# A change to a kernel

A Trainium2 kernel in raw Bass for eight cores. Each change is traced through the code before it is run; then its result is given, and at the end why.

## The inputs

From the reference program:

~~~python
D_MODEL = 1024
BATCH = 4
SEQ = 8192
DEPTH = 1
CHUNK = 64
MIX_WIDTH = D_MODEL
CONV_WIDTH = MIX_WIDTH // 2
CONV_GROUPS = 8
CONV_K = 3
GMLP_WIDTH = MIX_WIDTH - CONV_WIDTH
GMLP_HEADS = 8
GMLP_HEAD_DIM = GMLP_WIDTH // GMLP_HEADS
GMLP_BLOCK = 128
D_FF = 4 * D_MODEL
IN_PROJ = 3 * CONV_WIDTH + 2 * GMLP_WIDTH
EPS = 1e-6
kernel_name = "hybrid_conv_gmlp_parallel_block"
def setup_inputs(seed: int = 0) -> dict:
    key = jax.random.key(seed)
    ks = jax.random.split(key, 16)
    f32 = jnp.float32
    nrm = lambda k, shape, scale: (jax.random.normal(k, shape, f32) * scale)
    return {
        "x": jax.random.normal(ks[0], (BATCH, SEQ, D_MODEL), f32),
        "norm1_g": 1.0 + nrm(ks[1], (DEPTH, D_MODEL), 0.02),
        "w_in": nrm(ks[2], (DEPTH, D_MODEL, IN_PROJ), D_MODEL ** -0.5),
        "conv_w": nrm(ks[3], (DEPTH, CONV_WIDTH, CONV_K), CONV_K ** -0.5),
        "gmlp_ln_g": 1.0 + nrm(ks[4], (DEPTH, GMLP_WIDTH), 0.02),
        "gmlp_ln_b": nrm(ks[5], (DEPTH, GMLP_WIDTH), 0.02),
        "gmlp_ws": nrm(ks[6], (DEPTH, GMLP_HEADS, GMLP_BLOCK, GMLP_BLOCK), GMLP_BLOCK ** -0.5),
        "gmlp_bs": 1.0 + nrm(ks[7], (DEPTH, GMLP_HEADS, GMLP_BLOCK), 0.02),
        "out_norm_conv_g": 1.0 + nrm(ks[8], (DEPTH, CONV_WIDTH), 0.02),
        "out_norm_gmlp_g": 1.0 + nrm(ks[9], (DEPTH, GMLP_WIDTH), 0.02),
        "w_out": nrm(ks[10], (DEPTH, MIX_WIDTH, D_MODEL), MIX_WIDTH ** -0.5),
        "norm2_g": 1.0 + nrm(ks[11], (DEPTH, D_MODEL), 0.02),
        "w_up": nrm(ks[12], (DEPTH, D_MODEL, D_FF), D_MODEL ** -0.5),
        "w_down": nrm(ks[13], (DEPTH, D_FF, D_MODEL), D_FF ** -0.5),
        "final_g": 1.0 + nrm(ks[14], (D_MODEL,), 0.02),
    }
~~~

## The kernel

This version passes the check below. Parts that the changes do not touch are left out, as marked.

~~~python
import contextlib
import numpy as np
import concourse.bass as bass
import concourse.mybir as mybir
from concourse.bass_utils import run_bass_kernel_spmd
F32 = mybir.dt.float32
BF16 = mybir.dt.bfloat16
ALU = mybir.AluOpType
AF = mybir.ActivationFunctionType
NCORES = 8
D = 1024
SEQ = 8192
BATCH = 4
TOK = SEQ * BATCH // NCORES
MT = 512
NMT = TOK // MT
NGRP = NMT // 2
EPS = 1e-6
NPRM = 52
HW = 32
ENGS = ("pe", "act", "dve", "pool", "sp")
class Op:
    __slots__ = ("eng", "fn", "dma_key", "deps", "needs_inc", "sem", "semval", "waits", "idx", "dur", "seq",
                 "slack", "nbytes", "preds", "succs", "npred", "ready_t", "start", "finish", "bl", "prio")
    def __init__(self, eng, fn, dma_key, idx, dur):
        self.eng = eng
# ... lines 27 to 29 left out
        self.dur = dur
# ... lines 31 to 35 left out
class Sched:
# ... lines 37 to 41 left out
    def add(self, eng, fn, reads=(), writes=(), dma_key=None, dur=None, n=512, nbytes=0, prio=1, seq=False,
            slack=0.0):
# ... lines 44 to 54 left out
        op.seq = seq
        op.slack = slack
        op.nbytes = nbytes
# ... lines 58 to 165 left out
    def resolve(self):
        for op in self.ops:
# ... lines 168 to 174 left out
            op.waits = list(need.values())
# ... lines 176 to 184 left out
    def assign(self, eng_sems, dma_sems):
        cnt = {e: 0 for e in ENGS}
        dcnt = {}
        for op in self.ops:
# ... lines 189 to 192 left out
            elif op.needs_inc:
                cnt[op.eng] += 1
                op.sem = eng_sems[op.eng]
                op.semval = cnt[op.eng]
        self.final_dma = dict(dcnt)
    def emit(self, eng, e):
        waited = {}
        for op in self.by_eng[eng]:
            best = {}
            for d in op.waits:
                key = id(d.sem)
                if d.semval > best.get(key, (None, 0))[1]:
                    best[key] = (d.sem, d.semval)
            for key, (sem, val) in best.items():
                if waited.get(key, 0) >= val:
                    continue
                e.wait_ge(sem, val)
                waited[key] = val
# ... lines 211 to 215 left out
def build_program():
    nc = bass.Bass("TRN2", target_bir_lowering=False)
    S = Sched()
    xT = nc.dram_tensor("xT", [NMT, 128, 8 * MT], F32, kind="ExternalInput").ap()
    xh = nc.dram_tensor("xh", [128, 8, HW], F32, kind="ExternalInput").ap()
    prm_d = nc.dram_tensor("prm", [128, NPRM], F32, kind="ExternalInput").ap()
    bsf_d = nc.dram_tensor("bsf", [128, 4, 128], F32, kind="ExternalInput").ap()
    wst_d = nc.dram_tensor("wst", [128, 8, 128], F32, kind="ExternalInput").ap()
    w_in = nc.dram_tensor("w_in", [D, 2560], F32, kind="ExternalInput").ap()
# ... lines 225 to 227 left out
    oT = nc.dram_tensor("oT", [NMT, 128, 8 * MT], F32, kind="ExternalOutput").ap()
    def cut(w):
        return w.rearrange("(k p) n -> p k n", p=128)
    pieces = [(cut(w_in[:, 2048:2560]), 512), (cut(w_in[:, 0:1024]), 1024), (cut(w_in[:, 1024:2048]), 1024),
# ... lines 232 to 235 left out
    NPIECE = len(pieces)
    es = contextlib.ExitStack()
    with es:
        def sb(name, shape, dt):
            return es.enter_context(nc.sbuf_tensor(name, shape, dt))
        X = [sb(f"X{i}", [128, 8, MT], F32) for i in range(3)]
# ... lines 242 to 253 stand in the diff
        RL = [sb(f"RL{i}", [128, MT], F32) for i in range(3)]
        RING = [sb(f"RING{i}", [128, 8, 1024], BF16) for i in range(4)]
        PRM = sb("PRM", [128, NPRM], F32)
        BIAS = sb("BIAS", [128, 4, 128], F32)
# ... lines 258 to 283 stand in the diff
            return v
        def alloc_bank():
            return nxt("bank", 7)
        SBANK = 7
        def pe_group(bank, mms, reads, seq=True, slack=0.0, gate=()):
            def fn(e, mms=mms):
                ins = None
                for (o, l, r, st, sp) in mms:
                    ins = e.matmul(o, lhsT=l, rhs=r, start=st, stop=sp)
                return ins
            dur = sum(0.0025 + max(r.shape[-1], 96) / 2400.0 for (_o, _l, r, _a, _b) in mms)
            banks = bank if isinstance(bank, list) else [bank]
            S.add("pe", fn, reads=reads, writes=[("ps", b) for b in banks] + list(gate), dur=dur, seq=seq, slack=slack)
        def wk(slot, qs=(0, 1, 2, 3)):
            return [("W", slot)] + [("Wq", slot, q) for q in qs]
        def cast_part(i, q, dst, src, nb):
            S.add("pool", lambda e: e.dma_start(out=dst, in_=src), writes=[("Wq", i % 4, q)],
                  dma_key=("cast", i, q), nbytes=nb, seq=True)
        def cast_quarter(i, q):
            src, n = pieces[i]
            cast_part(i, q, RING[i % 4][:, :, 256 * q:256 * (q + 1)], src[:, :, 256 * q:256 * (q + 1)], 4 * 128 * 2048)
        def load_piece(i):
            src, n = pieces[i]
            slot = i % 4
            S.add("pool", lambda e: e.dma_start(out=RING[slot][:, :, 0:n], in_=src), writes=wk(slot),
                  dma_key=("cast", i), nbytes=4 * 128 * 8 * n, seq=True)
        def load_x(m, reads=()):
            xb = m % 3
            for j in range(4):
                src = xT[m, :, 2 * MT * j:2 * MT * (j + 1)].rearrange("p (k t) -> p k t", k=2)
                S.add("sp", lambda e, src=src, j=j: e.dma_start(out=X[xb][:, 2 * j:2 * j + 2, :], in_=src),
                      reads=list(reads), writes=[("X", xb, 2 * j), ("X", xb, 2 * j + 1)], dma_key=("xl", xb, j),
                      nbytes=4 * 128 * 2 * MT)
        def store_x(m, j, lo=0, hi=MT, tag=None):
            xb = m % 3
            dst = oT[m].rearrange("p (k t) -> p k t", k=8)[:, 2 * j:2 * j + 2, lo:hi]
            keys = [("X", xb, 2 * j), ("X", xb, 2 * j + 1)] if tag is None else [("Xh", 2 * j, tag), ("Xh", 2 * j + 1, tag)]
            S.add("sp", lambda e: e.dma_start(out=dst, in_=X[xb][:, 2 * j:2 * j + 2, lo:hi]),
                  reads=keys, writes=[("out", m, j, tag)],
                  dma_key=("xs", xb if tag is None else 3 + tag, j), nbytes=4 * 128 * 2 * (hi - lo))
        def rstd_from_ms(out_ap, in_ap, reads, wkey, n):
            S.add("act", lambda e: e.activation(out=out_ap, in_=in_ap, func=AF.Ln, bias=EPST[:, :], scale=1.0),
# ... lines 326 to 334 stand in the diff
                else:
                    qi = nxt("sqf", 2)
                    sq, skey = SQF[qi], ("SQF", qi)
                S.add("act", lambda e, c=c, sq=sq: e.activation(out=sq[:, :], in_=src[:, c, :], func=AF.Square),
# ... lines 339 to 365 stand in the diff
            pe_group(SBANK, [(PS[SBANK][:, 0:HW], ONESD[:, :], SQH[:, k, :], k == 0, k == 7) for k in range(8)],
                     reads=[("VH", 0), ("const",)], seq=False, slack=1.0)
            rstd_from_ms(RSH, PS[SBANK][:, 0:HW], [("ps", SBANK)], ("YB", 1), HW)
            for k in range(8):
                S.add("dve", lambda e, k=k: e.scalar_tensor_tensor(
                    out=HH[:, k, :], in0=XH[:, k, :], scalar=pcol(G1, k), in1=RSH,
                    op0=ALU.mult, op1=ALU.mult),
                    reads=[("YB", 0), ("YB", 1), ("const",)], writes=[("VH", 1)], n=HW)
        def halo_z(hc):
            WBC, WXU = RING[1], RING[2]
            mms = []
# ... lines 377 to 383 left out
                                WXU[:, k, c * 128:(c + 1) * 128], HH[:, k, :], k == 0, k == 7))
            pe_group(SBANK, mms, reads=[("VH", 1)] + wk(1, (2 + hc,)) + wk(2, (hc,)))
            psv = PS[SBANK][:, 0:4 * HW].rearrange("p (c j) -> p c j", c=2)
            S.add("act", lambda e: e.activation(out=CH[:, 2 * hc:2 * hc + 2, :], in_=psv[:, :, 0:HW], func=AF.Identity),
                  reads=[("ps", SBANK)], writes=[("CH", hc), ("YB", 2)], n=64)
            S.add("dve", lambda e: e.tensor_tensor(
# ... lines 390 to 400 stand in the diff
                for k in range(8):
                    pe_group(banks, [(PS[banks[t]][:, :], HT[:, hm, k, t * 128:(t + 1) * 128], WV[:, k, 0:512],
                                      k == 0, k == 7) for t in range(4)],
                             reads=[("HT", hm, k), ("Wq", 0, k // 4)])
            for u in range(2):
                for t in (2 * u, 2 * u + 1):
                    bank = banks[t]
                    if m > 0:
# ... lines 409 to 421 stand in the diff
                S.add("dve", lambda e, ts=ts: e.tensor_scalar(out=LNM[:, ts, 0], in0=LNS[:, 0, ts],
                                                              scalar1=1.0 / 512.0, scalar2=None, op0=ALU.mult),
                      reads=skeys, writes=[mkey], n=2)
                S.add("dve", lambda e, ts=ts: e.tensor_tensor(out=LNS[:, 2, ts], in0=LNM[:, ts, 0],
                                                              in1=LNM[:, ts, 0], op=ALU.mult),
                      reads=[mkey], writes=[("LNS", 2, u)], n=2)
                S.add("dve", lambda e, ts=ts: e.scalar_tensor_tensor(
# ... lines 429 to 444 stand in the diff
                               "B": (RING[1], 0, 1, c // 2)}[which]
            bank = alloc_bank()
            pe_group(bank, [(PS[bank][:, :], W[:, k, off + c * 128:off + (c + 1) * 128], HT[:, hm, k, :],
                             k == 0, k == 7) for k in range(8)],
                     reads=[("HT", hm, k) for k in range(8)] + wk(slot, (q,)))
            return bank
        def conv_c(c, bC):
            ci = nxt("ct", 2)
# ... lines 453 to 500 stand in the diff
                for t in range(4):
# ... lines 502 to 531 stand in the diff
                out=X[xb][:, dc, :], in0=PS[bank][:, :], in1=X[xb][:, dc, :], op=ALU.add),
                reads=[("ps", bank), ("X", xb, dc)], writes=[("X", xb, dc)])
        def out_proj(m):
            xb, mm_ = m % 3, m % 2
            WO = RING[3]
            for dc in range(8):
                bank = alloc_bank()
# ... lines 539 to 542 left out
        def ffn_up(m, p, gate=()):
            hm = m % 2
            slot = (4 + 2 * p) % 4
            WU = RING[slot]
            for fc in range(8):
                bank = alloc_bank()
                pe_group(bank, [(PS[bank][:, :], WU[:, k, fc * 128:(fc + 1) * 128], HT[:, hm, k, :],
# ... lines 550 to 576 stand in the diff
            xb, hm = m % 3, m % 2
            slot_w = (5 + 2 * p) % 4
            WD = RING[slot_w]
            HM = MT // 2
# ... lines 581 to 591 stand in the diff
                    S.add("act", lambda e, dc=dc, lo=lo, hi=hi: e.activation(
                        out=VS[:, dc, :], in_=X[xb][:, dc, lo:hi], func=AF.Square),
                        reads=[("Xh", dc, hf)], writes=[("VS", dc)], n=HM)
# ... lines 595 to 601 stand in the diff
                        out=X[xb][:, k, lo:hi], in0=X[xb][:, k, lo:hi], scalar=pcol(GF, k), in1=RS[rs][:, 0:HM],
                        op0=ALU.mult, op1=ALU.mult),
                        reads=[("Xh", k, hf), ("RS", rs), ("const",)], writes=[("Xh", k, hf)], n=HM + 40)
                for j in range(4):
                    store_x(m, j, lo, hi, hf)
# ... lines 607 to 687 stand in the diff
                    continue
                ffn_up(mB, p)
                idx = 8 + 2 * p
                if idx < NPIECE:
                    load_piece(idx)
# ... lines 693 to 699 stand in the diff
                    load_x(mB + 2)
                ffn_down(mB, p)
                idx = 9 + 2 * p
                if idx < NPIECE:
# ... lines 704 to 711 stand in the diff
        dma_sems = {k: es.enter_context(nc.semaphore("dma_" + "_".join(str(x) for x in k))) for k in dma_keys}
        S.assign(eng_sems, dma_sems)
        block = es.enter_context(nc.Block())
        @block.tensor
        def _(e):
            S.emit("pe", e)
        @block.scalar
        def _(e):
            S.emit("act", e)
        @block.vector
        def _(e):
            S.emit("dve", e)
        @block.gpsimd
        def _(e):
            S.emit("pool", e)
        @block.sync
        def _(e):
# ... lines 729 to 749 left out
    bs = f(inp["gmlp_bs"][0])
# ... lines 751 to 766 left out
        xh = np.zeros((HW, D), np.float32)
# ... lines 768 to 786 left out
~~~

## The check

Each version is built for the chip and then run in the instruction-level simulator with its race detector on. The run must end, and the outputs must be finite and agree with the reference within bounds. A version can fail by a data race, a semaphore race, a deadlock, NaN or inf, wrong values, a read of memory that it has not written, or a refusal by the build. The simulator fills memory that was never written with NaN and refuses most reads of bytes that still belong to an earlier tile.

## Change 1, to the kernel above

~~~diff
--- before.py
+++ after.py
@@ -242,12 +242,15 @@
         HT = sb("HT", [128, 2, 8, MT], BF16)
         SQF = [sb(f"SQF{i}", [128, MT], F32) for i in range(2)]
         SACC = [sb(f"SACC{i}", [128, MT], F32) for i in range(2)]
-        SSUM = sb("SSUM", [128, MT], BF16)
-        RS = [sb(f"RS{i}", [128, MT], F32) for i in range(3)]
-        Z = sb("Z", [128, 4, MT + 2], F32)
+        SSUM = [sb(f"SSUM{i}", [128, MT], BF16) for i in range(2)]
+        RS = [sb(f"RS{i}", [128, MT], F32) for i in range(2)]
+        RSF = [sb(f"RSF{i}", [128, MT], F32) for i in range(2)]
+        R2 = [sb(f"R2{i}", [128, MT], F32) for i in range(2)]
+        MS = [sb(f"MS{i}", [128, MT], F32) for i in range(2)]
+        Z = [sb(f"Z{i}", [128, MT + 2], F32) for i in range(2)]
+        ZT = sb("ZT", [128, 4, 2], F32)
         CT = [sb(f"CT{i}", [128, MT], F32) for i in range(2)]
         YA = sb("YA", [128, 4, MT], F32)
-        T2 = [sb(f"T2{i}", [128, MT], F32) for i in range(2)]
         YB = sb("YB", [128, 4, MT], F32)
         VH = sb("VH", [128, 4, MT], BF16)
         ATY = sb("ATY", [128, 16 * MT], BF16)
@@ -258,26 +261,27 @@
         WST = sb("WST", [128, 8, 128], BF16)
         ONESD = sb("ONESD", [128, 128], BF16)
         ONESE = sb("ONESE", [128, 128], BF16)
+        ONE1 = sb("ONE1", [128, 64], BF16)
         EPST = sb("EPST", [128, 1], F32)
+        LNE = sb("LNE", [128, 2, 4], F32)
         LNS = sb("LNS", [128, 3, 4], F32)
         LNM = sb("LNM", [128, 4, 2], F32)
         LNR = sb("LNR", [128, 4], F32)
         LNB = sb("LNB", [128, 4], F32)
         PS = [es.enter_context(nc.psum_tensor(f"PS{i}", [128, MT], F32)) for i in range(8)]
-        BSF = YA[:, 0, :].rearrange("p (c i) -> p c i", c=4)
+        BSF = RL[2][:, :].rearrange("p (c i) -> p c i", c=4)
         XH = YB[:, 0, 0:8 * HW].rearrange("p (k j) -> p k j", k=8)
         RSH = YB[:, 1, 0:HW]
         CH = YB[:, 2, 0:4 * HW].rearrange("p (c j) -> p c j", c=4)
         ZH = YB[:, 3, 0:4 * HW].rearrange("p (c j) -> p c j", c=4)
         SQH = VH[:, 0, 0:8 * HW].rearrange("p (k j) -> p k j", k=8)
         HH = VH[:, 1, 0:8 * HW].rearrange("p (k j) -> p k j", k=8)
-        ONE1 = VH[:, 2, 0:64]
         AT = ATY[:].rearrange("p (f t) -> p f t", f=8)
         YN = ATY[:].rearrange("p (m e t) -> p m e t", m=2, e=8)
         G1, G2, GF, GCONV, GGM, GLN, BLN, CW = 0, 8, 16, 24, 28, 32, 36, 40
         def pcol(base, k):
             return PRM[:, base + k:base + k + 1]
-        state = {"bank": 0, "sacc": 0, "sqf": 0, "rs": 0, "ct": 0, "t2": 0, "rl": 0}
+        state = {"bank": 0, "sacc": 0, "sqf": 0, "rs": 0, "ct": 0, "rl": 0, "ss": 0, "z": 0}
         def nxt(name, n):
             v = state[name]
             state[name] = (v + 1) % n
@@ -326,9 +330,10 @@
                   reads=reads + [("const",)], writes=[wkey], n=n + 90)
             S.add("act", lambda e: e.activation(out=out_ap, in_=out_ap, func=AF.Exp, scale=-0.5),
                   reads=[wkey], writes=[wkey], n=n)
-        def rms_stats(src, src_keys, n, ones, gate=()):
+        def sum_squares(src, src_keys, n, ones, gate=()):
             ai = nxt("sacc", 2)
-            acc, akey, tkey = SACC[ai], ("SACC", ai), ("SSUM",)
+            si = nxt("ss", 2)
+            acc, akey, tkey = SACC[ai], ("SACC", ai), ("SSUM", si)
             for c in range(n):
                 if c == 0:
                     sq, skey = acc, akey
@@ -339,27 +344,58 @@
                       reads=[src_keys[c]] + list(gate), writes=[skey])
                 if c == 0:
                     continue
-                dst, dkey = (SSUM, tkey) if c == n - 1 else (acc, akey)
+                dst, dkey = (SSUM[si], tkey) if c == n - 1 else (acc, akey)
                 S.add("dve", lambda e, sq=sq, dst=dst: e.tensor_tensor(
                     out=dst[:, :], in0=acc[:, :], in1=sq[:, :], op=ALU.add),
                     reads=[akey, skey], writes=[dkey])
-            pe_group(SBANK, [(PS[SBANK][:, :], ones[:, :], SSUM[:, :], True, True)],
+            pe_group(SBANK, [(PS[SBANK][:, :], ones[:, :], SSUM[si][:, :], True, True)],
                      reads=[tkey, ("const",)], seq=False, slack=0.4)
-            slot = nxt("rs", 3)
-            rstd_from_ms(RS[slot][:, :], PS[SBANK][:, :], [("ps", SBANK)], ("RS", slot), MT)
-            return slot
-        def normalize(out_fn, src_fn, gbase, n, slot, in_keys, out_keys):
+            return si
+        def normalize(out_fn, src_fn, gbase, n, rs, rskey, in_keys, out_keys):
             for k in range(n):
                 S.add("dve", lambda e, k=k: e.scalar_tensor_tensor(
-                    out=out_fn(k), in0=src_fn(k), scalar=pcol(gbase, k), in1=RS[slot][:, :],
+                    out=out_fn(k), in0=src_fn(k), scalar=pcol(gbase, k), in1=rs[:, :],
                     op0=ALU.mult, op1=ALU.mult),
-                    reads=[in_keys[k], ("RS", slot), ("const",)], writes=[out_keys[k]], n=MT + 40)
-        def x_norm(m, gbase, gate=()):
+                    reads=[in_keys[k], rskey, ("const",)], writes=[out_keys[k]], n=MT + 40)
+        def gain_cast(m, gbase, k, eng, gate=()):
+            xb, hm = m % 3, m % 2
+            if eng == "act":
+                S.add("act", lambda e: e.activation(out=HT[:, hm, k, :], in_=X[xb][:, k, :], func=AF.Identity,
+                                                    scale=pcol(gbase, k)),
+                      reads=[("X", xb, k), ("const",)] + list(gate), writes=[("HT", hm, k)], n=MT + 110)
+            else:
+                S.add("dve", lambda e: e.tensor_scalar(out=HT[:, hm, k, :], in0=X[xb][:, k, :],
+                                                       scalar1=pcol(gbase, k), scalar2=None, op0=ALU.mult),
+                      reads=[("X", xb, k), ("const",)] + list(gate), writes=[("HT", hm, k)], dur=0.45)
+        def norm1(m, engs="aaaaaaaa", gate=()):
             xb, hm = m % 3, m % 2
             xk = [("X", xb, k) for k in range(8)]
-            slot = rms_stats(X[xb], xk, 8, ONESD, gate)
-            normalize(lambda k: HT[:, hm, k, :], lambda k: X[xb][:, k, :], gbase, 8, slot, xk,
-                      [("HT", hm, k) for k in range(8)])
+            for k in range(8):
+                gain_cast(m, G1, k, "act" if engs[k] == "a" else "dve", gate)
+            si = sum_squares(X[xb], xk, 8, ONESD, gate)
+            rs = nxt("rs", 2)
+            S.add("act", lambda e: e.activation(out=RS[rs][:, :], in_=PS[SBANK][:, :], func=AF.Ln, bias=EPST[:, :],
+                                                scale=1.0),
+                  reads=[("ps", SBANK), ("const",)], writes=[("RS", rs)], n=MT + 90)
+            S.add("act", lambda e: e.activation(out=MS[hm][:, :], in_=PS[SBANK][:, :], func=AF.Identity,
+                                                bias=EPST[:, :], scale=1.0),
+                  reads=[("ps", SBANK), ("const",)], writes=[("MS", hm)], n=MT + 90)
+            S.add("act", lambda e: e.activation(out=R2[hm][:, :], in_=RS[rs][:, :], func=AF.Exp, scale=-1.0),
+                  reads=[("RS", rs)], writes=[("R2", hm)])
+            pe_group(SBANK, [(PS[SBANK][:, HW * t:HW * (t + 1)], SSUM[si][:, 128 * t:128 * (t + 1)],
+                              ONESD[:, 0:HW], True, True) for t in range(4)],
+                     reads=[("SSUM", si), ("const",)], seq=False, slack=0.4)
+            psv = PS[SBANK][:, 0:4 * HW].rearrange("p (t j) -> p t j", t=4)
+            S.add("dve", lambda e: e.tensor_scalar(out=LNE[:, hm, :], in0=psv[:, :, 0], scalar1=EPS,
+                                                   scalar2=EPS * EPS, op0=ALU.mult, op1=ALU.add),
+                  reads=[("ps", SBANK)], writes=[("LNE", hm)], n=4)
+        def norm2(m):
+            xb, hm = m % 3, m % 2
+            xk = [("X", xb, k) for k in range(8)]
+            for k in range(8):
+                gain_cast(m, G2, k, "act")
+            sum_squares(X[xb], xk, 8, ONESD)
+            rstd_from_ms(RSF[hm][:, :], PS[SBANK][:, :], [("ps", SBANK)], ("RSF", hm), MT)
         def halo_norm():
             S.add("act", lambda e: e.activation(out=SQH, in_=XH, func=AF.Square),
                   reads=[("YB", 0)], writes=[("VH", 0)], n=256)
@@ -390,11 +426,16 @@
                 out=ZH[:, 2 * hc:2 * hc + 2, :], in0=psv[:, :, HW:2 * HW], in1=CH[:, 2 * hc:2 * hc + 2, :],
                 op=ALU.mult),
                 reads=[("ps", SBANK), ("CH", hc), ("YB", 2)], writes=[("ZH", hc), ("YB", 3)], n=64)
-            S.add("dve", lambda e: e.tensor_copy(out=Z[:, 2 * hc:2 * hc + 2, 0:2],
+            S.add("dve", lambda e: e.tensor_copy(out=ZT[:, 2 * hc:2 * hc + 2, :],
                                                  in_=ZH[:, 2 * hc:2 * hc + 2, HW - 2:HW]),
-                  reads=[("ZH", hc), ("YB", 3)], writes=[("Z", 2 * hc), ("Z", 2 * hc + 1)], n=4)
+                  reads=[("ZH", hc), ("YB", 3)], writes=[("ZT", 2 * hc), ("ZT", 2 * hc + 1)], n=4)
+        def vhat(m):
+            if m % 2 == 0:
+                return VH, [("VH", t) for t in range(4)]
+            return YN[:, 1, 4:8, :], [("ATY", 12 + t) for t in range(4)]
         def stage1_v(m):
             hm = m % 2
+            vh, vk = vhat(m)
             WV = RING[0]
             banks = [alloc_bank() for _t in range(4)]
             if m == 0:
@@ -409,13 +450,12 @@
                         pe_group(bank, [(PS[bank][:, :], HT[:, hm, k, t * 128:(t + 1) * 128], WV[:, k, 0:512],
                                          k == 0, k == 7) for k in range(8)],
                                  reads=[("HT", hm, k) for k in range(8)] + wk(0))
-                    r1, r2 = nxt("rl", 3), nxt("rl", 3)
-                    S.add("act", lambda e, t=t, bank=bank, r1=r1: e.activation(
-                        out=RL[r1][:, :], in_=PS[bank][:, :], func=AF.Identity, accum_out=LNS[:, 0, t:t + 1]),
-                        reads=[("ps", bank)], writes=[("RL", r1), ("LNS", 0, t)], dur=0.7)
-                    S.add("act", lambda e, t=t, bank=bank, r2=r2: e.activation(
-                        out=RL[r2][:, :], in_=PS[bank][:, :], func=AF.Square, accum_out=LNS[:, 1, t:t + 1]),
-                        reads=[("ps", bank)], writes=[("RL", r2), ("LNS", 1, t)], dur=0.7)
+                    S.add("act", lambda e, t=t, bank=bank: e.activation(
+                        out=vh[:, t, :], in_=PS[bank][:, :], func=AF.Identity, accum_out=LNS[:, 0, t:t + 1]),
+                        reads=[("ps", bank)], writes=[vk[t], ("LNS", 0, t)], dur=0.78)
+                    S.add("act", lambda e, t=t, bank=bank: e.activation(
+                        out=vh[:, t, :], in_=PS[bank][:, :], func=AF.Square, accum_out=LNS[:, 1, t:t + 1]),
+                        reads=[("ps", bank)], writes=[vk[t], ("LNS", 1, t)], dur=0.78)
                 ts = slice(2 * u, 2 * u + 2)
                 skeys = [("LNS", a, t) for a in range(2) for t in (2 * u, 2 * u + 1)]
                 mkey = ("LNM", u)
@@ -429,16 +469,26 @@
                     out=LNM[:, ts, 1], in0=LNS[:, 1, ts], scalar=1.0 / 512.0, in1=LNS[:, 2, ts],
                     op0=ALU.mult, op1=ALU.subtract),
                     reads=skeys + [("LNS", 2, u)], writes=[mkey], n=2)
-                rstd_from_ms(LNR[:, ts], LNM[:, ts, 1], [mkey], ("LNR", u), 2)
+                S.add("dve", lambda e, ts=ts: e.tensor_tensor(out=LNM[:, ts, 1], in0=LNM[:, ts, 1],
+                                                              in1=LNE[:, hm, ts], op=ALU.add),
+                      reads=[mkey, ("LNE", hm)], writes=[mkey], n=2)
+                S.add("act", lambda e, ts=ts: e.activation(out=LNR[:, ts], in_=LNM[:, ts, 1], func=AF.Ln),
+                      reads=[mkey], writes=[("LNR", u)], n=2)
+                S.add("act", lambda e, ts=ts: e.activation(out=LNR[:, ts], in_=LNR[:, ts], func=AF.Exp, scale=-0.5),
+                      reads=[("LNR", u)], writes=[("LNR", u)], n=2)
                 S.add("dve", lambda e, ts=ts: e.scalar_tensor_tensor(
                     out=LNB[:, ts], in0=LNM[:, ts, 0], scalar=-1.0, in1=LNR[:, ts], op0=ALU.mult, op1=ALU.mult),
                     reads=[("LNR", u), mkey], writes=[("LNB", u)], n=2)
                 for t in (2 * u, 2 * u + 1):
                     bank = banks[t]
                     S.add("act", lambda e, t=t, bank=bank: e.activation(
-                        out=VH[:, t, :], in_=PS[bank][:, :], func=AF.Identity,
+                        out=vh[:, t, :], in_=PS[bank][:, :], func=AF.Identity,
                         bias=LNB[:, t:t + 1], scale=LNR[:, t:t + 1]),
-                        reads=[("ps", bank), ("LNR", u), ("LNB", u)], writes=[("VH", t)], n=MT + 190)
+                        reads=[("ps", bank), ("LNR", u), ("LNB", u)], writes=[vk[t]], n=MT + 190)
+        def ybuf(m, which):
+            first = (m == 0) or (m > 1 and which == "a")
+            Y, key = (YA, "YA") if first else (YB, "YB")
+            return Y, [(key, c) for c in range(4)]
         def conv_mms(m, c, which):
             hm = m % 2
             W, off, slot, q = {"C": (RING[1], 512, 1, 2 + c // 2), "X": (RING[2], 0, 2, c // 2),
@@ -453,48 +503,57 @@
             S.add("act", lambda e: e.activation(out=CT[ci][:, :], in_=PS[bC][:, :], func=AF.Identity),
                   reads=[("ps", bC)], writes=[("CT", ci)])
             return ci
-        def conv_z(c, ci, bX):
+        def conv_z(m, c, ci, bX):
+            hm = m % 2
+            Y, yk = ybuf(m, "a")
+            zi = nxt("z", 2)
+            S.add("dve", lambda e: e.tensor_tensor(out=CT[ci][:, :], in0=CT[ci][:, :], in1=R2[hm][:, :], op=ALU.mult),
+                  reads=[("CT", ci), ("R2", hm)], writes=[("CT", ci)])
+            S.add("dve", lambda e: e.tensor_copy(out=Z[zi][:, 0:2], in_=ZT[:, c, :]),
+                  reads=[("ZT", c)], writes=[("Z", zi, 0)], n=2)
             S.add("dve", lambda e: e.tensor_tensor(
-                out=Z[:, c, 2:2 + MT], in0=PS[bX][:, :], in1=CT[ci][:, :], op=ALU.mult),
-                reads=[("ps", bX), ("CT", ci)], writes=[("Z", c)])
-            S.add("act", lambda e: e.activation(out=YA[:, c, :], in_=Z[:, c, 2:2 + MT], func=AF.Identity,
+                out=Z[zi][:, 2:2 + MT], in0=PS[bX][:, :], in1=CT[ci][:, :], op=ALU.mult),
+                reads=[("ps", bX), ("CT", ci)], writes=[("Z", zi, 1)])
+            S.add("dve", lambda e: e.tensor_copy(out=ZT[:, c, :], in_=Z[zi][:, MT:MT + 2]),
+                  reads=[("Z", zi, 1)], writes=[("ZT", c)], n=2)
+            S.add("act", lambda e: e.activation(out=Y[:, c, :], in_=Z[zi][:, 2:2 + MT], func=AF.Identity,
                                                 scale=pcol(CW, 3 * c + 2)),
-                  reads=[("Z", c), ("const",)], writes=[("YA", c)], n=MT + 110)
+                  reads=[("Z", zi, 1), ("const",)], writes=[yk[c]], n=MT + 110)
             for tap in (1, 0):
                 S.add("dve", lambda e, tap=tap: e.scalar_tensor_tensor(
-                    out=YA[:, c, :], in0=Z[:, c, tap:tap + MT], scalar=pcol(CW, 3 * c + tap), in1=YA[:, c, :],
+                    out=Y[:, c, :], in0=Z[zi][:, tap:tap + MT], scalar=pcol(CW, 3 * c + tap), in1=Y[:, c, :],
                     op0=ALU.mult, op1=ALU.add),
-                    reads=[("Z", c), ("YA", c), ("const",)], writes=[("YA", c)], n=MT + 40)
-        def conv_b(c, bB):
+                    reads=[("Z", zi, 0), ("Z", zi, 1), yk[c], ("const",)], writes=[yk[c]], n=MT + 40)
+        def conv_b(m, c, bB):
+            Y, yk = ybuf(m, "a")
             S.add("dve", lambda e: e.tensor_tensor(
-                out=YA[:, c, :], in0=PS[bB][:, :], in1=YA[:, c, :], op=ALU.mult),
-                reads=[("ps", bB), ("YA", c)], writes=[("YA", c)])
-            S.add("dve", lambda e: e.tensor_copy(out=Z[:, c, 0:2], in_=Z[:, c, MT:MT + 2]),
-                  reads=[("Z", c)], writes=[("Z", c)], n=2)
-        def stage1_conv(m):
+                out=Y[:, c, :], in0=PS[bB][:, :], in1=Y[:, c, :], op=ALU.mult),
+                reads=[("ps", bB), yk[c]], writes=[yk[c]])
+        def conv(m, cs, halo=None):
+            if m > 1:
+                for c in cs:
+                    bC = conv_mms(m, c, "C")
+                    ci = conv_c(c, bC)
+                    bX = conv_mms(m, c, "X")
+                    conv_z(m, c, ci, bX)
+                    bB = conv_mms(m, c, "B")
+                    conv_b(m, c, bB)
+                return
+            bX = [conv_mms(m, c, "X") for c in cs]
+            bC = [conv_mms(m, c, "C") for c in cs]
+            ci = [conv_c(c, b) for c, b in zip(cs, bC)]
             if m == 0:
-                for hc in range(2):
-                    cs = (2 * hc, 2 * hc + 1)
-                    bX = [conv_mms(m, c, "X") for c in cs]
-                    bC = [conv_mms(m, c, "C") for c in cs]
-                    ci = [conv_c(c, b) for c, b in zip(cs, bC)]
-                    halo_z(hc)
-                    for c, i_, b in zip(cs, ci, bX):
-                        conv_z(c, i_, b)
-                    bB = [conv_mms(m, c, "B") for c in cs]
-                    for c, b in zip(cs, bB):
-                        conv_b(c, b)
-                return
-            for c in range(4):
-                bC = conv_mms(m, c, "C")
-                ci = conv_c(c, bC)
-                bX = conv_mms(m, c, "X")
-                conv_z(c, ci, bX)
-                bB = conv_mms(m, c, "B")
-                conv_b(c, bB)
+                halo_z(cs[0] // 2)
+            for c, i_, b in zip(cs, ci, bX):
+                conv_z(m, c, i_, b)
+            bB = [conv_mms(m, c, "B") for c in cs]
+            for c, b in zip(cs, bB):
+                conv_b(m, c, b)
         def stage1_su(m):
             hm = m % 2
             WXU = RING[2]
+            vh, vk = vhat(m)
+            Y, yk = ybuf(m, "b")
             for c in range(4):
                 bS, bU = alloc_bank(), alloc_bank()
                 mms = []
@@ -502,30 +561,35 @@
                     for hh in range(2):
                         h = 2 * c + hh
                         mms.append((PS[bS][64 * hh:64 * hh + 64, t * 128:(t + 1) * 128],
-                                    VH[:, t, h * 64:(h + 1) * 64], WST[:, h, :], True, True))
-                pe_group(bS, mms, reads=[("VH", t) for t in range(4)] + [("WST",)])
+                                    vh[:, t, h * 64:(h + 1) * 64], WST[:, h, :], True, True))
+                pe_group(bS, mms, reads=vk + [("WST",)])
                 pe_group(bU, [(PS[bU][:, :], WXU[:, k, 512 + c * 128:512 + (c + 1) * 128], HT[:, hm, k, :],
                                k == 0, k == 7) for k in range(8)],
                          reads=[("HT", hm, k) for k in range(8)] + wk(2, (2 + c // 2,)))
-                ti = nxt("t2", 2)
+                ti = nxt("rl", 3)
                 bias_b = BIAS[:, c, :].unsqueeze(1).broadcast_to([128, 4, 128])
                 S.add("dve", lambda e, c=c, ti=ti, bS=bS, bias_b=bias_b: e.scalar_tensor_tensor(
-                    out=T2[ti][:, :].rearrange("p (t i) -> p t i", t=4),
+                    out=RL[ti][:, :].rearrange("p (t i) -> p t i", t=4),
                     in0=PS[bS][:, :].rearrange("p (t i) -> p t i", t=4),
                     scalar=pcol(GLN, c), in1=bias_b, op0=ALU.mult, op1=ALU.add),
-                    reads=[("ps", bS), ("BIAS",), ("const",)], writes=[("T2", ti)], n=MT + 40)
+                    reads=[("ps", bS), ("BIAS",), ("const",)], writes=[("RL", ti)], n=MT + 40)
                 S.add("dve", lambda e, c=c, ti=ti, bU=bU: e.tensor_tensor(
-                    out=YB[:, c, :], in0=PS[bU][:, :], in1=T2[ti][:, :], op=ALU.mult),
-                    reads=[("ps", bU), ("T2", ti)], writes=[("YB", c)])
+                    out=Y[:, c, :], in0=PS[bU][:, :], in1=RL[ti][:, :], op=ALU.mult),
+                    reads=[("ps", bU), ("RL", ti)], writes=[yk[c]])
         def y_norm(m, which):
             mm_ = m % 2
-            if which == "a":
-                src, key, gbase, ebase = YA, "YA", GCONV, 0
-            else:
-                src, key, gbase, ebase = YB, "YB", GGM, 4
-            yk = [(key, c) for c in range(4)]
-            slot = rms_stats(src, yk, 4, ONESE)
-            normalize(lambda c: YN[:, mm_, ebase + c, :], lambda c: src[:, c, :], gbase, 4, slot, yk,
+            gbase, ebase = (GCONV, 0) if which == "a" else (GGM, 4)
+            src, yk = ybuf(m, which)
+            sum_squares(src, yk, 4, ONESE)
+            rs = nxt("rs", 2)
+            S.add("dve", lambda e: e.scalar_tensor_tensor(
+                out=RS[rs][:, :], in0=MS[mm_][:, :], scalar=EPS, in1=PS[SBANK][:, :], op0=ALU.mult, op1=ALU.add),
+                reads=[("MS", mm_), ("ps", SBANK)], writes=[("RS", rs)], n=MT + 40)
+            S.add("act", lambda e: e.activation(out=RS[rs][:, :], in_=RS[rs][:, :], func=AF.Ln),
+                  reads=[("RS", rs)], writes=[("RS", rs)])
+            S.add("act", lambda e: e.activation(out=RS[rs][:, :], in_=RS[rs][:, :], func=AF.Exp, scale=-0.5),
+                  reads=[("RS", rs)], writes=[("RS", rs)])
+            normalize(lambda c: YN[:, mm_, ebase + c, :], lambda c: src[:, c, :], gbase, 4, RS[rs], ("RS", rs), yk,
                       [("ATY", mm_ * 8 + ebase + c) for c in range(4)])
         def add_to_x(xb, dc, bank):
             S.add("dve", lambda e: e.tensor_tensor(
@@ -550,27 +614,39 @@
                                  k == 0, k == 7) for k in range(8)],
                          reads=[("HT", hm, k) for k in range(8)] + wk(slot), gate=gate if fc == 0 else ())
                 ri = nxt("rl", 3)
-                S.add("act", lambda e, ri=ri, bank=bank: e.activation(out=RL[ri][:, :], in_=PS[bank][:, :],
-                                                                      func=AF.Relu),
-                      reads=[("ps", bank)], writes=[("RL", ri)])
+                S.add("dve", lambda e, ri=ri, bank=bank: e.scalar_tensor_tensor(
+                    out=RL[ri][:, :], in0=PS[bank][:, :], scalar=0.0, in1=RSF[hm][:, :], op0=ALU.max, op1=ALU.mult),
+                    reads=[("ps", bank), ("RSF", hm)], writes=[("RL", ri)], n=MT + 40)
                 S.add("act", lambda e, ri=ri, fc=fc: e.activation(
                     out=AT[:, fc, hm * MT:(hm + 1) * MT], in_=RL[ri][:, :], func=AF.Square),
                     reads=[("RL", ri)], writes=[("ATY", fc * 2 + hm)])
-        def ffn_down(m, p):
+        def ffn_down(m, p, close=False):
             xb, hm = m % 3, m % 2
             slot = (5 + 2 * p) % 4
             WD = RING[slot]
-            for dc in range(8):
+            if close:
+                bs = [alloc_bank() for _ in range(2)]
+                for (f0, f1) in ((0, 6), (6, 8)):
+                    for dc in range(2):
+                        pe_group(bs[dc], [(PS[bs[dc]][:, :], WD[:, fc, dc * 128:(dc + 1) * 128],
+                                           AT[:, fc, hm * MT:(hm + 1) * MT], fc == 0, fc == 7)
+                                          for fc in range(f0, f1)],
+                                 reads=[("ATY", fc * 2 + hm) for fc in range(f0, f1)] + wk(slot))
+                for dc in range(2):
+                    add_to_x(xb, dc, bs[dc])
+            for dc in range(2 if close else 0, 8):
                 bank = alloc_bank()
                 pe_group(bank, [(PS[bank][:, :], WD[:, fc, dc * 128:(dc + 1) * 128],
                                  AT[:, fc, hm * MT:(hm + 1) * MT], fc == 0, fc == 7) for fc in range(8)],
                          reads=[("ATY", fc * 2 + hm) for fc in range(8)] + wk(slot))
                 add_to_x(xb, dc, bank)
-        def final(m):
+        def final(m, gate=()):
             xb = m % 3
             xk = [("X", xb, k) for k in range(8)]
-            slot = rms_stats(X[xb], xk, 8, ONESD)
-            normalize(lambda k: X[xb][:, k, :], lambda k: X[xb][:, k, :], GF, 8, slot, xk, xk)
+            sum_squares(X[xb], xk, 8, ONESD, gate)
+            rs = nxt("rs", 2)
+            rstd_from_ms(RS[rs][:, :], PS[SBANK][:, :], [("ps", SBANK)], ("RS", rs), MT)
+            normalize(lambda k: X[xb][:, k, :], lambda k: X[xb][:, k, :], GF, 8, RS[rs], ("RS", rs), xk, xk)
             for j in range(4):
                 store_x(m, j)
         def tail_down_final(m, p):
@@ -581,11 +657,21 @@
             VS = VH[:].rearrange("p t (u j) -> p (t u) j", u=2)
             for hf in range(2):
                 lo, hi = hf * HM, (hf + 1) * HM
+                early = [alloc_bank() for _ in range(4)] if hf == 0 else []
+                for (f0, f1) in ((0, 6), (6, 8)):
+                    for dc, bank in enumerate(early):
+                        pe_group(bank, [(PS[bank][:, 0:HM], WD[:, fc, dc * 128:(dc + 1) * 128],
+                                         AT[:, fc, hm * MT + lo:hm * MT + hi], fc == 0, fc == 7)
+                                        for fc in range(f0, f1)],
+                                 reads=[("ATY", fc * 2 + hm) for fc in range(f0, f1)] + wk(slot_w))
                 for dc in range(8):
-                    bank = alloc_bank()
-                    pe_group(bank, [(PS[bank][:, 0:HM], WD[:, fc, dc * 128:(dc + 1) * 128],
-                                     AT[:, fc, hm * MT + lo:hm * MT + hi], fc == 0, fc == 7) for fc in range(8)],
-                             reads=[("ATY", fc * 2 + hm) for fc in range(8)] + wk(slot_w))
+                    if dc < len(early):
+                        bank = early[dc]
+                    else:
+                        bank = alloc_bank()
+                        pe_group(bank, [(PS[bank][:, 0:HM], WD[:, fc, dc * 128:(dc + 1) * 128],
+                                         AT[:, fc, hm * MT + lo:hm * MT + hi], fc == 0, fc == 7) for fc in range(8)],
+                                 reads=[("ATY", fc * 2 + hm) for fc in range(8)] + wk(slot_w))
                     S.add("dve", lambda e, dc=dc, bank=bank, lo=lo, hi=hi: e.tensor_tensor(
                         out=X[xb][:, dc, lo:hi], in0=PS[bank][:, 0:HM], in1=X[xb][:, dc, lo:hi], op=ALU.add),
                         reads=[("ps", bank), ("X", xb, dc)], writes=[("Xh", dc, hf)], n=HM)
@@ -595,7 +681,7 @@
                 for c in range(8):
                     pe_group(SBANK, [(PS[SBANK][:, 0:HM], ONESD[:, :], VS[:, c, :], c == 0, c == 7)],
                              reads=[("VS", c), ("const",)], seq=False, slack=0.4)
-                rs = nxt("rs", 3)
+                rs = nxt("rs", 2)
                 rstd_from_ms(RS[rs][:, 0:HM], PS[SBANK][:, 0:HM], [("ps", SBANK)], ("RS", rs), HM)
                 for k in range(8):
                     S.add("dve", lambda e, k=k, lo=lo, hi=hi, rs=rs: e.scalar_tensor_tensor(
@@ -607,81 +693,106 @@
         S.add("sp", lambda e: e.dma_start(out=PRM[:, :], in_=prm_d), writes=[("prm",)], dma_key=("misc", 0),
               nbytes=26624)
         load_x(0)
-        for kh in range(2):
-            cast_part(0, kh, RING[0][:, 4 * kh:4 * kh + 4, 0:512], pieces[0][0][:, 4 * kh:4 * kh + 4, :],
-                      4 * 128 * 2048)
-        for (i, q) in ((2, 0), (1, 2), (1, 0), (2, 1), (1, 3), (1, 1), (2, 2), (2, 3)):
+        for kh in range(4):
+            cast_part(0, kh, RING[0][:, 2 * kh:2 * kh + 2, 0:512], pieces[0][0][:, 2 * kh:2 * kh + 2, :],
+                      4 * 128 * 1024)
+        for (i, q) in ((2, 0), (1, 2), (1, 0)):
             cast_quarter(i, q)
-        load_piece(3)
         WSF = [RL[0][:, :].rearrange("p (h i) -> p h i", h=4), RL[1][:, :].rearrange("p (h i) -> p h i", h=4)]
-        late = [("Wq", 0, 0)]
-        S.add("sp", lambda e: e.dma_start(out=XH, in_=xh), reads=late, writes=[("YB", 0)], dma_key=("misc", 4),
+        S.add("sp", lambda e: e.dma_start(out=XH, in_=xh), reads=[("Wq", 0, 1)], writes=[("YB", 0)], dma_key=("misc", 4),
               nbytes=131072)
+        load_x(1, reads=[("Wq", 0, 3)])
+        for (i, q) in ((2, 1), (1, 3), (1, 1), (2, 2), (2, 3)):
+            cast_quarter(i, q)
+        late = [("Wq", 1, 0)]
         S.add("sp", lambda e: e.dma_start(out=WSF[0], in_=wst_d[:, 0:4, :]), reads=late, writes=[("RL", 0)],
               dma_key=("misc", 2), nbytes=262144)
         S.add("sp", lambda e: e.dma_start(out=WSF[1], in_=wst_d[:, 4:8, :]), reads=late, writes=[("RL", 1)],
               dma_key=("misc", 3), nbytes=262144)
-        S.add("sp", lambda e: e.dma_start(out=BSF, in_=bsf_d), reads=late, writes=[("YA", 0)], dma_key=("misc", 1),
+        S.add("sp", lambda e: e.dma_start(out=BSF, in_=bsf_d), reads=late, writes=[("RL", 2)], dma_key=("misc", 1),
               nbytes=262144)
-        load_x(1, reads=[("Wq", 1, 2)])
+        load_piece(3)
         def consts(e):
             e.memset(ONESD[:, :], 1.0 / D)
             e.memset(ONESE[:, :], 1.0 / 512.0)
-            e.memset(ONE1, 1.0)
+            e.memset(ONE1[:, :], 1.0)
             return e.memset(EPST[:, :], EPS)
-        S.add("dve", consts, writes=[("const0",), ("VH", 2)], n=300)
+        S.add("dve", consts, writes=[("const0",), ("ONE1",)], n=300)
         S.add("act", lambda e: e.activation(out=LNB[:, 0:1], in_=EPST[:, :], func=AF.Ln),
               reads=[("const0",)], writes=[("LNB", 0)], n=1)
         S.add("dve", lambda e: e.tensor_copy(out=PRM[:, 0:1], in_=PRM[:, 0:1]),
               reads=[("const0",), ("prm",)], writes=[("const",)], n=1)
-        x_norm(0, G1)
-        S.add("dve", lambda e: e.tensor_copy(out=WST[:, 0:4, :], in_=WSF[0]),
-              reads=[("RL", 0)], writes=[("WST",)])
-        S.add("dve", lambda e: e.tensor_copy(out=WST[:, 4:8, :], in_=WSF[1]),
-              reads=[("RL", 1)], writes=[("WST",)])
-        S.add("dve", lambda e: e.memset(WST[64:128, :, 0:64], 0.0), reads=[("WST",)], writes=[("WST",)])
-        mms = []
-        for c in range(4):
-            for hh in range(2):
-                mms.append((PS[SBANK][64 * hh:64 * hh + 64, c * 128:(c + 1) * 128], ONE1,
-                            WST[:, 2 * c + hh, :], True, True))
-        halo_norm()
-        pe_group(SBANK, mms, reads=[("WST",), ("VH", 2)], seq=False, slack=1.0)
-        S.add("dve", lambda e: e.tensor_tensor(out=BIAS[:, :, :],
-                                               in0=PS[SBANK][:, :].rearrange("p (c i) -> p c i", c=4),
-                                               in1=PRM[:, BLN:BLN + 4].unsqueeze(2).broadcast_to([128, 4, 128]),
-                                               op=ALU.mult),
-              reads=[("ps", SBANK), ("const",)], writes=[("BIAS",)])
-        S.add("dve", lambda e: e.tensor_tensor(out=BIAS[:, :, :], in0=BIAS[:, :, :], in1=BSF, op=ALU.add),
-              reads=[("BIAS",), ("YA", 0)], writes=[("BIAS",)])
+        def spatial_consts():
+            S.add("dve", lambda e: e.tensor_copy(out=WST[:, 0:4, :], in_=WSF[0]),
+                  reads=[("RL", 0)], writes=[("WST",)])
+            S.add("dve", lambda e: e.tensor_copy(out=WST[:, 4:8, :], in_=WSF[1]),
+                  reads=[("RL", 1)], writes=[("WST",)])
+            S.add("dve", lambda e: e.memset(WST[64:128, :, 0:64], 0.0), reads=[("WST",)], writes=[("WST",)])
+            mms = []
+            for c in range(4):
+                for hh in range(2):
+                    mms.append((PS[SBANK][64 * hh:64 * hh + 64, c * 128:(c + 1) * 128], ONE1[:, :],
+                                WST[:, 2 * c + hh, :], True, True))
+            pe_group(SBANK, mms, reads=[("WST",), ("ONE1",)], seq=False, slack=1.0)
+            S.add("dve", lambda e: e.tensor_tensor(out=BIAS[:, :, :],
+                                                   in0=PS[SBANK][:, :].rearrange("p (c i) -> p c i", c=4),
+                                                   in1=PRM[:, BLN:BLN + 4].unsqueeze(2).broadcast_to([128, 4, 128]),
+                                                   op=ALU.mult),
+                  reads=[("ps", SBANK), ("const",)], writes=[("BIAS",)])
+            S.add("dve", lambda e: e.tensor_tensor(out=BIAS[:, :, :], in0=BIAS[:, :, :], in1=BSF, op=ALU.add),
+                  reads=[("BIAS",), ("RL", 2)], writes=[("BIAS",)])
         for g in range(NGRP):
             mA, mB = 2 * g, 2 * g + 1
             last = g == NGRP - 1
-            stage1_v(mA)
-            x_norm(mB, G1)
-            stage1_conv(mA)
-            y_norm(mA, "a")
-            stage1_su(mA)
-            y_norm(mA, "b")
-            stage1_v(mB)
-            load_piece(4)
-            stage1_conv(mB)
-            load_piece(5)
-            y_norm(mB, "a")
-            stage1_su(mB)
-            load_piece(6)
-            y_norm(mB, "b")
+            if g == 0:
+                norm1(mA, "dadadada")
+                halo_norm()
+                stage1_v(mA)
+                conv(mA, (0, 1))
+                norm1(mB)
+                stage1_v(mB)
+                load_piece(4)
+                conv(mB, (0, 1))
+                spatial_consts()
+                conv(mA, (2, 3))
+                y_norm(mA, "a")
+                conv(mB, (2, 3))
+                load_piece(5)
+                y_norm(mB, "a")
+                stage1_su(mA)
+                y_norm(mA, "b")
+                stage1_su(mB)
+                load_piece(6)
+                y_norm(mB, "b")
+            else:
+                stage1_v(mA)
+                norm1(mB)
+                conv(mA, (0, 1, 2, 3))
+                y_norm(mA, "a")
+                stage1_su(mA)
+                y_norm(mA, "b")
+                stage1_v(mB)
+                load_piece(4)
+                conv(mB, (0, 1, 2, 3))
+                load_piece(5)
+                y_norm(mB, "a")
+                stage1_su(mB)
+                load_piece(6)
+                y_norm(mB, "b")
             out_proj(mA)
-            x_norm(mA, G2)
+            norm2(mA)
             out_proj(mB)
             load_piece(7)
-            x_norm(mB, G2)
+            norm2(mB)
             for p in range(4):
                 ffn_up(mA, p, gate=[("gate", g, p)])
-                if p == 0 and not last:
-                    load_x(mA + 2, reads=[("gate", g, 0)])
+                if p == 0:
+                    if g > 0:
+                        final(mA - 1, gate=[("gate", g, 0)])
+                    if not last:
+                        load_x(mA + 2, reads=[("gate", g, 0)])
                 if last and p == 3:
-                    ffn_down(mA, p)
+                    ffn_down(mA, p, close=True)
                     final(mA)
                     ffn_up(mB, p)
                     tail_down_final(mB, p)
@@ -693,7 +804,7 @@
                 elif not last:
                     load_piece(idx - NPIECE)
                 if p == 3:
-                    x_norm(mA + 2, G1, gate=[("gate", g, 3)])
+                    norm1(mA + 2, gate=[("gate", g, 3)])
                 ffn_down(mA, p)
                 if p == 3:
                     final(mA)
@@ -704,8 +815,6 @@
                     load_piece(idx)
                 elif not last:
                     load_piece(idx - NPIECE)
-            if not last:
-                final(mB)
         S.schedule()
         dma_keys = S.resolve()
         eng_sems = {e_: es.enter_context(nc.semaphore(f"sem_{e_}")) for e_ in ENGS}
~~~

### Trace

1. The diff in order:
   - Buffers: `SSUM` becomes two. `RS` goes from three to two. `RSF`, `R2`, `MS` are added (two fp32 tiles each). `Z` becomes two tiles of `MT + 2`. `ZT` is added and `T2` goes.
   - `ONE1` and `LNE` become tensors, and `BSF` moves to `RL[2]`.
   - `sum_squares`, `gain_cast`, `norm1` and `norm2` defer the rstd and use `SBANK`.
   - `halo_z` writes `ZT`. `vhat` puts odd tiles in ATY blocks 12 to 15. Statistics scratch goes to `vh`.
   - `ybuf`, `conv_z`, `conv`, `stage1_su` and `y_norm` get new buffers and keys.
   - `ffn_up` uses DVE max times `RSF`. `ffn_down(close)` and the tail split their groups into 0..6 and 6..8.
   - The prologue loads are reordered, group 0 is interleaved, and `final(mB)` moves to p 0 of the next group.

2. Space. Every `sb` line is visible: `X` on 241, 242 to 253 in the first hunk, 254 to 257 printed, and 258 onward in the second hunk. Growth in bytes per partition: SSUM +1024, RS -2048, RSF, R2 and MS +4096 each, Z 8224 to 4112, ZT +32, T2 -4096, ONE1 +128, LNE +32. The net is +3248.

3. The total may be close to the limit, so it is added in full.
   - X 3*16384 = 49152.
   - HT 2*8*512*2 = 16384, running 65536.
   - SQF 4096 and SACC 4096, running 73728.
   - SSUM 2048, running 75776.
   - RS, RSF, R2, MS 4*4096, running 92160.
   - Z 2*514*4 = 4112 and ZT 32, running 96304.
   - CT 4096, running 100400.
   - YA and YB 16384, running 116784.
   - VH 4096, running 120880.
   - ATY 16384, running 137264.
   - RL 3*2048 = 6144, running 143408.
   - RING 4*16384 = 65536, running 208944.
   - PRM 208, running 209152.
   - BIAS 2048 and WST 2048, running 213248.
   - ONESD 256, ONESE 256, ONE1 128, running 213888.
   - EPST 4, LNE 32, LNS 48, LNM 32, LNR 16, LNB 16, total 214036.

4. What is the limit? The Trainium skill, on SBUF ("SBUF size: 192, 224, or 256?"), gives 224 KiB active on trn2 less 16 KiB of DMA-descriptor scratch, about 208 KiB. That is 229376 - 16384 = 212992. The old total is 214036 - 3248 = 210788, which fits with about 2,000 to spare. The new total is over by about 1,200 bytes.

5. Could something release the space? All tensors are entered in one `ExitStack` and stay open together, so nothing is reused. The scratch is really needed, because `cast_part` and `load_piece` issue casting DMAs from the pool queue, whose descriptor rings live in that carveout. Padding could only add bytes. The visible constructor, `bass.Bass("TRN2", target_bir_lowering=False)`, passes no argument that shrinks the scratch. The overflow stands unless the builder's own reserve is smaller than stated.

6. Check by whole KiB: 48+16+4+4+2+16+4+8+8+4+16+6+64+2+2 = 204 KiB = 208896. The odd ones are 4112+32+208+640+148 = 5140. The sum is 214036 again.

7. The remaining places, briefly. Algebra of `norm1`: HT holds x*g, so products are raw = true / r. The layer norm needs var_raw + EPS*(ms+EPS). `scalar1=EPS, scalar2=EPS * EPS` gives exactly that, and its matmul puts tokens on partitions by using `SSUM` as lhsT. Conv uses `R2` = 1/(ms+EPS) once on C, so Z holds the true value. Only the raw B remains, and `y_norm` adds EPS*MS, which cancels it. The values agree.

8. `ffn_up`: max(raw, 0)*`RSF`, then squared, equals relu(true) squared. `RSF[hm]` is rewritten only by the next group's `norm2`, which is added after all four p reads. Each new DVE instruction has at most one PSUM tensor input: in `y_norm`, `MS` is SBUF and `PS[SBANK]` is PSUM.

9. Does `vhat` for odd m collide? Blocks 12..15 are `YN[:, 1, 4:8, :]`. `stage1_su(1)` reads those keys before `y_norm(1,"b")` writes them, while `y_norm(0)` uses 0..7 and `y_norm(1,"a")` uses 8..11. The keys match the bytes, both for YN and for AT's `fc * 2 + hm`.

10. Halo: `stage1_v(0)` writes `vh[:, 1, :]`, the bytes of `HH`, before `halo_z` reads `("VH", 1)`. This looks like a value fault. In the version before, `stage1_v(0)` also writes `VH[:, t, :]` ahead of `stage1_conv(0)`. Both versions leave the same final normalised v in those bytes, so the disturbance of two boundary tokens per core is unchanged in size by this diff. The scaling of `ZH` is also unchanged. It adds no new failure against a bound that the earlier version met, though it does not vouch for the values themselves.

11. Group 0 interleave: conv 0 (0,1), conv 1 (0,1), conv 0 (2,3), conv 1 (2,3). For each channel c the order of `ZT` is halo, tile 0, tile 1. `halo_z(1)` uses YB 2 and 3 before conv 1 (2,3) writes them, and conv 1 (0,1) writes only YB 0 and 1, whose XH and RSH readers in `halo_norm` were added earlier. `RL[0..2]` are read by `spatial_consts` before the first `nxt("rl", 3)` in `stage1_su`.

12. X slots: `final(mA - 1)` in group 1 is tile 1, slot 1, and `load_x(4)` into slot 1 follows its stores under `("X", 1, ..)`. Group 3 finalises tile 5, then tile 6 by `final(mA)` and tile 7 by the tail. Every tile is stored once.

13. Split accumulation in `close`: start only at fc 0, stop at fc 7, each group in its own bank. Another bank's start between them clears nothing here, since clearing is by bank. In the tail, four early banks plus later ones rotate over seven under `("ps", b)` keys.

14. Weighing: dataflow, scaling and rotation hold on the printed lines. The scheduler's dependency code is left out and is not judged. The one definite fault is the SBUF sum, 214036 against about 212,800, met during allocation before any instruction runs. The forecast is a refusal by the build for lack of space, with the exact size of the builder's reserve as the remaining doubt.

Verdict before the run: the build refuses it (chance of passing: 21 in 100).

### Result

The version was refused by the build.

~~~text
AssertionError: ran out of SBUF while allocating tensor WST (dt.bfloat16[128, 8, 128]); need 2048B, have 1568B (base=227776, top=229344)
  line 886, in kernel: _CACHE["nc"] = build_program()
  line 261, in build_program: WST = sb("WST", [128, 8, 128], BF16)
  line 240, in sb: return es.enter_context(nc.sbuf_tensor(name, shape, dt))
~~~

## Trying a fix

Steps 3 and 4 found this overflow: `WST` needs 2048B where 1568B remain, base 227776 under top 229344. A bf16 `MS` returns 2048B. The first `stage1_v` still reads key `k // 4` although `cast_part` now fills two k each; that needs `k // 2`.

~~~diff
--- before.py
+++ after.py
@@ -247,5 +247,5 @@
         RSF = [sb(f"RSF{i}", [128, MT], F32) for i in range(2)]
         R2 = [sb(f"R2{i}", [128, MT], F32) for i in range(2)]
-        MS = [sb(f"MS{i}", [128, MT], F32) for i in range(2)]
+        MS = [sb(f"MS{i}", [128, MT], BF16) for i in range(2)]
         Z = [sb(f"Z{i}", [128, MT + 2], F32) for i in range(2)]
         ZT = sb("ZT", [128, 4, 2], F32)
@@ -443,5 +443,5 @@
                     pe_group(banks, [(PS[banks[t]][:, :], HT[:, hm, k, t * 128:(t + 1) * 128], WV[:, k, 0:512],
                                       k == 0, k == 7) for t in range(4)],
-                             reads=[("HT", hm, k), ("Wq", 0, k // 4)])
+                             reads=[("HT", hm, k), ("Wq", 0, k // 2)])
             for u in range(2):
                 for t in (2 * u, 2 * u + 1):
~~~

`WST` through `LNB` need 2836 bytes, at most 3072 if each is padded to 64. With 2048 returned, 3616 remain. `MS` enters only as `EPS` times its value, so bf16 rounding is negligible. Key `k // 2` orders each matmul after its own cast. The halo overlap of step 10 and the left-out scheduler remain as risks, smaller than the two faults closed. Chance of passing: 82 in 100.

The patched version passed the check.

The run confirms that the patched version fits and passes; it was not run on a chip. The `MS` line cures the overflow. It gives up fp32 precision in `MS`, which counts only through `EPS`. The `k // 2` hunk was not run alone, so its need rests on the printed keys. The message does not show how each tensor is padded: the tensors before `WST` sum to 211200 bytes and the scratch adds 16384, which leaves 192 bytes of the base of 227776 to padding and the builder's own reserve. A single `CT` tile would also return 2048 bytes, but not by itself: for `m` of 0 and 1, `conv` calls `conv_c` for both channels of `cs` before the first `conv_z`, so the second channel would overwrite the first one's values unless those calls were reordered.

## Why change 1 failed

The rule that decides the case comes from the message: each new tensor must fit between base, where the open tensors end, and top. The 16 KiB of descriptor scratch comes from the skill page on SBUF. Before the change the visible sum was 3248 bytes lower, which left room for the small tensors that follow `WST` as well.

The printed lines also show a second fault, which no run isolated. A reader's key should name the part that holds its bytes. With two parts of four k each, `k // 4` did so; with four parts of two k each, only `k // 2` does. Under the old key the matmuls of k 2 and 3 wait for part 0 while their weights are in part 1, and those of k 4 to 7 wait for part 1 while theirs are in parts 2 and 3.

On a chip. The build refuses this version, so no program exists and nothing reaches a chip.

The trace in hindsight. The forecast was right, by the right cause. Steps 3 and 4 decided it: the sum 214036 recounts correctly, and the refusal settles the doubt about whether the builder's reserve is smaller than stated. Step 14 goes too far with "dataflow, scaling and rotation hold on the printed lines" and "The one definite fault is the SBUF sum". The trace never compared the four casts of weight piece 0 with the unchanged key in `stage1_v(0)`, which is on a printed line. The patched version mends that key, but no run shows what it would have done alone. Step 10 names a halo overwrite through `("VH", 1)`; the patched version keeps those lines and passes, which agrees with its forecast of no new failure and does not vouch for the halo values.

To carry over. When a change adds full-width tiles to a nearly full SBUF, total every tensor, each rounded up as the builder pads it, against about 208 KiB (the active size less the descriptor scratch). When a load is split into more parts, recompute the part index in every reader's key.
